# A change to a kernel

A Trainium2 kernel in raw Bass. Each change is traced through the code before it is run; then its result is given, and at the end why.

## The inputs

From the reference program:

~~~python
D_MODEL = 1024
BATCH = 1
SEQ = 512
DEPTH = 2
CHUNK = 64
Q_BLOCK = 128
N_MIXERS = 2
EPS = 1e-6
A_HEADS = 8
A_LAT = 128
IDX_HEADS = 8
IDX_DIM = 64
TOPK_MAX = 256
A_Q_COLS = A_HEADS * A_LAT
A_IN_COLS = A_Q_COLS + A_LAT + IDX_HEADS * IDX_DIM + IDX_DIM + IDX_HEADS
B_HEADS = D_MODEL // 256
B_DK = D_MODEL // B_HEADS
B_DV = 2 * B_DK
B_IN_COLS = 2 * D_MODEL + 2 * (B_HEADS * B_DV)
ROPE_BASE = 10000.0
D_FF = 2816
CONV_W = 3
N_A = (DEPTH + N_MIXERS - 1) // N_MIXERS
N_B = DEPTH // N_MIXERS
DEPTH_2 = 1
SG_WIDTH = 512
SG_GROUPS = 8
SG_GROUP_DIM = SG_WIDTH // SG_GROUPS
CHUNK_2 = 128
CV_WIDTH = 512
CV_KERNEL = 31
SB_HEADS = 8
SB_HEAD_DIM = 64
SB_WIDTH = SB_HEADS * SB_HEAD_DIM
N_BRANCH = 3
FFN_KERNEL = 3
IN_COLS = 2 * SG_WIDTH + 2 * CV_WIDTH + 3 * SB_WIDTH + N_BRANCH * D_MODEL
_drawn_inputs = setup_inputs
def setup_inputs(seed=0):
    out = dict(first_inputs(seed))
    for name, value in second_inputs(seed + 1).items():
        if name != "x":
            out[name + "_2"] = value
    return out
def setup_inputs(seed=0):
    import zlib
    import numpy as np
    out = dict(_drawn_inputs(seed))
    spreads = {}
    factors = {'a_q_g': 8.0,
     'a_k_g': 8.0,
     'b_out_g': 5.248,
     'f_conv_b': 4.351,
     'b_gate_2': 3.345,
     'sg_ln_g_2': 19.452,
     'sg_ln_b_2': 19.006,
     'cv_ln_g_2': 11.814,
     'cv_ln_b_2': 15.373,
     'q_norm_g_2': 61.638,
     'k_norm_g_2': 69.303,
     'sg_b_2': 6.705,
     'ln2_g_2': 5.458,
     'ffn_conv_b_2': 5.713}
    for name, (base, spread) in spreads.items():
        noise = np.random.default_rng([zlib.crc32(name.encode()), seed]).standard_normal(out[name].shape)
        drawn = base * np.exp(spread * noise) if base else spread * noise
        out[name] = __import__('jax').numpy.asarray(drawn.astype(out[name].dtype))
    for name, factor in factors.items():
        out[name] = (out[name] * factor).astype(out[name].dtype)
    return out
~~~

## The kernel

This version passes the check below. Parts that the changes do not touch are left out, as marked.

~~~python
from contextlib import ExitStack
import numpy as np
from itertools import chain
import concourse.bass as bass
from concourse import mybir
F = mybir.dt.float32
R = mybir.dt.float32r
I = mybir.dt.int32
ALU = mybir.AluOpType
ACT = mybir.ActivationFunctionType
AX = mybir.AxisListType
T = 512
# ... lines 13 to 66 left out
    at, out = 0, {}
# ... lines 68 to 72 left out
PARAMS = [("nm0", 8), ("nf0", 8), ("nm1", 8), ("nf1", 8), ("ln1", 8), ("ln2", 8), ("aq", 1), ("ak", 1),
          ("aiq", 1), ("aik", 1), ("bog", 16), ("cvw", 124), ("cvb", 4), ("cvg", 4), ("cvlb", 4),
          ("bgate", 24), ("qn", 1), ("kn", 1)]
PCOL = {}
_c = 0
for _n, _w in PARAMS:
    PCOL[_n] = _c
# ... lines 80 to 93 stand in the diff
    c[:, C_ONE] = 1.0
    rot = np.zeros((128, 1024 + 2048), np.float64)
    ang = np.arange(T, dtype=np.float32)[None, :] * (
        np.float32(1.0) / (np.float32(10000.0) ** (np.arange(0, 256, 2, dtype=np.float32) / np.float32(256))))[:, None]
    rot[:, 0:T] = np.cos(ang.astype(np.float64))
    rot[:, T:2 * T] = np.sin(ang.astype(np.float64))
    d = np.arange(T)[None, :] - np.arange(128)[:, None]
    for h in range(4):
        lg = np.log1p(-(2.0 ** (-5.0 - h)))
        rot[:, 1024 + T * h:1024 + T * (h + 1)] = np.where(d >= 0, np.exp(np.maximum(d, 0) * lg), 0.0) / 16.0
    tril = (f >= p).astype(np.float32)
    return c, rot.astype(np.float32), np.ascontiguousarray(tril)
# ... lines 106 to 110 left out
class Plan:
# ... lines 112 to 119 left out
        self.end = counted.end if counted else {}
        self.slot = counted.slot if counted else {}
        self.uses, self.user, self.begun = {}, {}, set()
        self.free, self.turn, self.longest_free = list(range(8)), 0, False
        self.hi_n = self.lo_n = self.in_n = 0
    def sig(self, name, key=None, by=1):
        n = self.count[name] = self.count.get(name, 0) + by
        self.value[name, key] = n
        return (self.sems[name] if self.sems else None), by
    def at(self, name, key=None):
        return (self.sems[name], self.known[name, key]) if self.sems else (None, 1)
# ... lines 131 to 139 left out
    def sc(self, a, n=T):
        return self.m["SC"][:, a:a + n]
    def con(self, a, n=128, p=128):
        return self.m["CON"][0:p, a:a + n]
# ... lines 144 to 150 left out
    def GF(self, a, n=T):
        return self.m["GF"][:, a:a + n]
# ... lines 153 to 176 left out
    def ps(self, key):
        return self.m["banks"][self.slot["ps", key]]
    def ahead(self, key, early=False):
        return self.index[key] + 1 + (RING if early else LEAD)
def bank(P, e, key, hold=False):
    b = P.free[0] if P.longest_free else min(P.free, key=lambda x: (x - P.turn) % 8)
    P.free.remove(b)
    P.turn = b + 1
    prev = P.user.get(("ps", b))
    P.user["ps", b] = key
    P.slot["ps", key] = b
    if not hold:
        P.free.append(b)
    if prev is not None:
        e.wait_ge(*P.freed("ps", prev))
    return P.m["banks"][b]
def drop(P, key):
    P.free.append(P.slot["ps", key])
# ... lines 195 to 197 left out
        at, w = P.places[P.order[i]]
# ... lines 199 to 208 left out
def hi_to(P, e, n):
    while P.hi_n < min(n, len(P.order)):
        i = P.hi_n
        P.hi_n += 1
        hi, lo, raw = w_parts(P, i)
# ... lines 214 to 216 left out
        e.activation(hi, raw, ACT.Copy).then_inc(*P.sig("w_hi", i))
def lo_to(P, e, n):
    while P.lo_n < min(n, len(P.order)):
        i = P.lo_n
        P.lo_n += 1
        hi, lo, raw = w_parts(P, i)
        e.wait_ge(*P.at("w_hi", i))
        e.tensor_tensor(lo, raw, hi.bitcast(F), ALU.subtract).then_inc(*P.sig("w_lo", i))
def unit(P, e, key, end):
    if key not in P.index:
        P.index[key] = len(P.order)
# ... lines 228 to 232 left out
    P.unit_end[i] = end
# ... lines 234 to 240 left out
def feature(P, e, key, rows, of=None, off=0, ready=None, hold=False):
# ... lines 242 to 248 left out
    t.then_inc(*P.sig("feat", key))
# ... lines 250 to 266 left out
def stat_mm(P, e, name, n, row, src, ready, half=False, first=False):
    b = P.ps((name, "sum"))
    z = P.con(C_H + 14 - row, n) if half else P.con(C_Z + 10 - row, n)
    e.wait_ge(*P.at(*ready))
    for j in range(4):
        t = e.matmul(b[:, j * n:(j + 1) * n], src[:, j * 128:(j + 1) * 128], z, start=first and j == 0, stop=True,
                     skip_group_check=True)
    t.then_inc(*P.sig("stat", (name, row)))
def rows_mm(P, e, name, r):
    b = bank(P, e, (name, "rows"))
    y = P.small(name, 4 * r)[1]
    e.wait_ge(*P.at("rstd", name))
    for j in range(4):
        t = e.matmul(b[0:r, j * 128:(j + 1) * 128], y[:, j * r:(j + 1) * r], P.con(C_ID), start=True, stop=True)
    t.then_inc(*P.sig("rows_mm", name))
def act_rows(P, e, name, r):
    e.wait_ge(*P.at("rows_mm", name))
    e.activation(P.m["ACC"][0:r, :], P.ps((name, "rows"))[0:r, :], ACT.Copy).then_inc(*P.sig("rows", name))
    P.end["ps", (name, "rows")] = ("rows", name)
# ... lines 286 to 295 stand in the diff
    e.wait_ge(*P.at("rstd", name))
    for j in range(4):
        l = y[:, j * r + row:j * r + row + 1].to_broadcast([128, 128])
        t = e.matmul(b[:, j * 128:(j + 1) * 128], l, P.con(C_ID), start=True, stop=True)
    t.then_inc(*P.sig("spread", (name, row)))
# ... lines 301 to 304 left out
def act_scale(P, e, ph, dst):
    e.wait_ge(*P.at("spread", (ph, 0)))
    e.activation(dst, P.ps((ph, "spread", 0)), ACT.Copy).then_inc(*P.sig("scale", ph))
    P.end["ps", (ph, "spread", 0)] = ("scale", ph)
def dve_rstd(P, e, name, r, n, last, norm=None):
# ... lines 310 to 312 left out
    if norm is None:
        e.tensor_scalar(a, src, 1.0 / n, EPS, ALU.mult, ALU.add).then_inc(*P.sig("st", (name, 0)))
    else:
        e.wait_ge(*P.at("norm_eps", norm))
        two = lambda v: v.rearrange("p (j r) -> p j r", j=4)
        e.scalar_tensor_tensor(two(a), two(src), 1.0 / n, P.norm_eps().unsqueeze(2).to_broadcast([128, 4, r]), ALU.mult,
                               ALU.add).then_inc(*P.sig("st", (name, 0)))
# ... lines 320 to 327 left out
    e.tensor_scalar(t, t, -0.5, 1.5, ALU.mult, ALU.add).then_inc(*P.sig("st", (name, 4)))
# ... lines 329 to 338 left out
    e.activation(P.H(k, 0), P.X(k), ACT.Identity, scale=P.par(ph, k)).then_inc(*P.sig("h_hi", (ph, k)))
def act_x_sq(P, e, ph, k, ready):
    if k == 0:
        e.activation(P.m["ACC"][:, :], P.X(0), ACT.Square).then_inc(*P.sig("acc0", ph))
# ... lines 343 to 347 left out
def dve_acc(P, e, ph, k):
# ... lines 349 to 354 left out
    e.tensor_tensor(acc, acc, P.SQ(P.slot_of("SQ", (ph, k))), ALU.add).then_inc(*P.sig("acc", (ph, k)))
    P.end["SQ", (ph, k)] = ("acc", (ph, k))
def dve_x_lo(P, e, ph, k):
    e.wait_ge(*P.at("h_hi", (ph, k)))
    e.scalar_tensor_tensor(P.H(k, 1), P.X(k), P.par(ph, k), P.H(k, 0).bitcast(F), ALU.mult, ALU.subtract).then_inc(
# ... lines 360 to 367 left out
def dve_norm(P, e, ph):
    dve_rstd(P, e, ph, 1, 1024, 0)
    a, y, _ = P.small(ph, 4)
# ... lines 371 to 374 left out
def dve_add_x(P, e, key, m, ready):
    e.wait_ge(*P.at("feat", key))
    if ready:
        e.wait_ge(*P.at(*ready))
    e.tensor_tensor(P.X(m), P.X(m), P.ps(key), ALU.add).then_inc(*P.sig("x", key))
# ... lines 380 to 400 left out
def act_ffn(P, e, L, ph, after, g_end, sc_end):
    fp = P.m["FP"]
    def up(g):
        for p in range(*FFN_GROUPS[g]):
            s = 2 * (p % 2)
            for m, slot in ((p, s), (FT + p, s + 1)):
                key = ("up", L, m)
                if p == 0 and slot == 0:
                    hi_to(P, e, P.ahead(key))
                    act_root(P, e, ph, 1)
                    hi_to(P, e, P.ahead(("up", L, 1)))
                    act_scale(P, e, ph, P.m["ACC"][:, :])
                    hi_to(P, e, P.ahead(("up", L, 1), True))
                    e.wait_ge(*P.at("fp", L))
                    for ev in sc_end:
                        e.wait_ge(*P.at(*ev))
                if p >= 2:
                    e.wait_ge(*P.at(*(("mul", (L, p - 2)) if slot == s else ("g_lo", (L, p - 2)))))
                e.wait_ge(*P.at("f_u", key))
                e.activation(P.sc(slot * T), P.ps(key), ACT.Identity, bias=fp[:, 4 * m + 3:4 * m + 4],
                             scale=fp[:, 4 * m + 2:4 * m + 3]).then_inc(*P.sig("tap2", key))
                hi_to(P, e, P.ahead(key, True) + (1 if p in (1, 2, 3) else 0))
            e.wait_ge(*P.at("conv", ("up", L, p)))
            e.activation(P.sc(s * T), P.sc(s * T), ACT.Silu).then_inc(*P.sig("silu", (L, p)))
            e.wait_ge(*P.at("mul", (L, p)))
            if p == 0 and g_end:
                e.wait_ge(*P.at(*g_end))
            if p == 16:
                e.wait_ge(*P.at("feat", ("dn", L, 0, 7)))
            e.activation(P.G(p % 16 * T), P.sc((s + 1) * T), ACT.Copy).then_inc(*P.sig("g_hi", (L, p)))
    def down(g):
        for m in range(8):
            key = ("dn", L, g, m)
            hi_to(P, e, P.ahead(key))
            if after and g == 2:
                act_x(P, e, after, m, ("x", key))
    up(0)
    up(1)
    down(0)
    up(2)
    down(1)
    down(2)
def dve_ffn(P, e, L, ph, after, sc_end):
    fp = P.m["FP"]
    dve_norm(P, e, ph)
    for ev in sc_end:
        e.wait_ge(*P.at(*ev))
    def up(g):
        for p in range(*FFN_GROUPS[g]):
            s = 2 * (p % 2)
            for m, slot in ((p, s), (FT + p, s + 1)):
                key, c = ("up", L, m), P.sc(slot * T)
                u = P.ps(key)
                e.wait_ge(*P.at("feat", key))
                if m == 0:
                    e.wait_ge(*P.at("scale", ph))
                e.tensor_tensor(u, u, P.m["ACC"][:, :], ALU.mult).then_inc(*P.sig("f_u", key))
                e.wait_ge(*P.at("tap2", key))
                e.scalar_tensor_tensor(c[:, 1:T], u[:, 0:T - 1], fp[:, 4 * m + 1:4 * m + 2], c[:, 1:T], ALU.mult,
                                       ALU.add).then_inc(*P.sig("tap1", key))
                e.wait_ge(*P.at("tap1", key))
                e.scalar_tensor_tensor(c[:, 2:T], u[:, 0:T - 2], fp[:, 4 * m:4 * m + 1], c[:, 2:T], ALU.mult,
                                       ALU.add).then_inc(*P.sig("conv", key))
                P.end["ps", key] = ("conv", key)
            ca, cb = P.sc(s * T), P.sc((s + 1) * T)
            e.wait_ge(*P.at("silu", (L, p)))
            e.wait_ge(*P.at("conv", ("up", L, FT + p)))
            e.tensor_tensor(cb, ca, cb, ALU.mult).then_inc(*P.sig("mul", (L, p)))
            e.wait_ge(*P.at("g_hi", (L, p)))
            e.tensor_tensor(P.G(8192 + p % 16 * T), cb, P.G(p % 16 * T).bitcast(F), ALU.subtract).then_inc(
                *P.sig("g_lo", (L, p)))
    def down(g):
        for m in range(8):
            dve_add_x(P, e, ("dn", L, g, m), m, ("x", ("dn", L, g - 1, m)) if g else None)
            if after and g == 2 and m:
                dve_x(P, e, after, m - 1)
        if after and g == 2:
            dve_x(P, e, after, 7)
    up(0)
    up(1)
    down(0)
    up(2)
    down(1)
    down(2)
# ... lines 485 to 499 left out
def pe_ret(P, e):
# ... lines 501 to 513 left out
    for h in range(4):
        for _ in tokens(P, e, ("bv", h), [("bv", h, u) for u in range(4)]):
# ... lines 516 to 541 left out
        def spread():
# ... lines 543 to 610 left out
                e.activation(P.m["ACC"][:, :], P.ps(("ret", h, 0)), ACT.Square).then_inc(*P.sig("acc0", name))
# ... lines 612 to 638 left out
def dve_ret(P, e, after, sc_end):
# ... lines 640 to 676 left out
    def add(h, mp, z):
# ... lines 678 to 731 left out
            e.tensor_tensor(P.TMP(t), r_sil(P, i), P.ps((name, "spread", 0)), ALU.mult).then_inc(*P.sig("y_norm", (h, i)))
# ... lines 733 to 755 left out
D_GROUPS = [(0, 0, "B"), (2, 0, "A"), (1, 0, "B"), (2, 1, "H"), (3, 0, "A"), (3, 1, "H"), (1, 1, "B"), (0, 1, "A")]
# ... lines 757 to 776 left out
def d_pt(P, k, lo):
    qb, _, place = D_GROUPS[k // 4]
# ... lines 779 to 796 left out
    at = 0
# ... lines 798 to 805 left out
def pe_dsa(P, e):
# ... lines 807 to 847 left out
    def pair(j):
# ... lines 849 to 854 left out
    P.longest_free = True
# ... lines 856 to 862 left out
    def keys():
# ... lines 864 to 880 left out
    def logits(k, qb, h):
        n, c = 128 * (qb + 1), slice(128 * qb, 128 * qb + 128)
        o = bank(P, e, ("lg", k))[:, 0:n]
        if k == 0:
            e.wait_ge(*P.at("k_lo"))
        if qb == (2 if h >= 4 else 0):
            e.wait_ge(*P.at("q_lo", h))
        mm3(e, o, d_q(P, h, 0)[:, c], d_q(P, h, 1)[:, c], d_k(P, 0)[:, 0:n], d_k(P, 1)[:, 0:n], True, True).then_inc(
            *P.sig("logits", k))
# ... lines 890 to 892 left out
        for kt in range(qb + 1):
# ... lines 894 to 904 left out
        for kt in range(qb + 1):
# ... lines 906 to 925 left out
    P.longest_free = False
# ... lines 927 to 929 left out
def act_dsa(P, e, after):
# ... lines 931 to 935 left out
        e.activation(d_iq(P, j, 0), P.ps(u), ACT.Identity, scale=P.par("aiq")).then_inc(*P.sig("ix_hi", j))
# ... lines 937 to 950 left out
        e.activation(d_raw(P, h), P.ps(u), ACT.Identity, scale=P.par("aq")).then_inc(*P.sig("q_raw", h))
# ... lines 952 to 993 left out
    def logits(k, qb, h):
        n, cl = 128 * (qb + 1), d_col(P, k % 4)
        e.wait_ge(*P.at("lg_max", k))
        if k >= 4:
            e.wait_ge(*P.at("p_turn", k - 4))
        e.activation(d_pb(P, k % 4)[:, 0:n], d_ms(P, k % 2)[:, 0:n], ACT.Exp, bias=cl[:, 0:1], scale=-1.0,
                     accum_out=cl[:, 1:2]).then_inc(*P.sig("p_exp", k))
# ... lines 1001 to 1035 left out
def dve_dsa(P, e, after):
    def index_low(j):
        hi, lo, key, par = ((d_iq(P, j, 0), d_iq(P, j, 1), ("aiq", j), P.par("aiq")) if j < 4 else
                            (d_ik(P, 0)[0:64, :], d_ik(P, 1)[0:64, :], ("aik",), P.par("aik")[0:64, :]))
# ... lines 1040 to 1042 left out
        e.scalar_tensor_tensor(lo, src, par, hi.bitcast(F), ALU.mult, ALU.subtract).then_inc(*P.sig("ix_lo", j))
        P.end["ps", key] = ("ix_lo", j)
    def sums(j):
        for qb in (1, 2, 3):
            for z in range(2):
# ... lines 1048 to 1056 left out
                else:
# ... lines 1058 to 1060 left out
                    e.scalar_tensor_tensor(s, r, g, s, ALU.mult, ALU.add).then_inc(*P.sig("ix_sum", (qb, h)))
# ... lines 1062 to 1069 left out
    def score(qb):
        n = 128 * (qb + 1)
        s, d = P.sc(D_SCO[qb], n), P.sc(D_SCO[qb] + 128 * qb, 128)
        if qb == 2:
            e.wait_ge(*P.at("spread", ("ik", 0)))
        e.wait_ge(*P.at("ix_sum", (qb, 7)))
        e.tensor_tensor(s, s, P.ps(("ik", "spread", 0))[:, 0:n], ALU.mult).then_inc(*P.sig("ix_score", qb))
        P.end["ps", ("ik", "spread", 0)] = ("ix_score", qb)
        e.wait_ge(*P.at("ix_score", qb))
        e.tensor_tensor(d, d, P.con(C_ADM), ALU.add).then_inc(*P.sig("tk", (qb, 0, 1)))
    def largest():
        m8 = P.m["SM"][:, 416:424]
        for qb in (2, 1, 3):
# ... lines 1083 to 1085 left out
            for it in range(D_TOPK):
                e.wait_ge(*P.at("tk", (qb, it, 1)))
                e.max(m8, src).then_inc(*P.sig("tk", (qb, it, 0)))
                e.wait_ge(*P.at("tk", (qb, it, 0)))
                e.match_replace(w, m8, src, GONE).then_inc(*P.sig("tk", (qb, it + 1, 1)))
# ... lines 1091 to 1098 left out
        for _ in range(n):
# ... lines 1100 to 1109 left out
    e.tensor_tensor(w, P.ps(("wi",))[:, 0:32].rearrange("p (j h) -> p j h", j=4),
                    P.m["SM"][:, 492:496].unsqueeze(2).to_broadcast([128, 4, 8]), ALU.mult).then_inc(*P.sig("wi", 0))
# ... lines 1112 to 1126 left out
    e.wait_ge(*P.at("spread", ("kst", 0)))
    e.wait_ge(*P.at("raw"))
    e.scalar_tensor_tensor(P.TMP(i), d_ac(P), P.par("ak"), P.ps(("kst", "spread", 0)), ALU.mult, ALU.mult).then_inc(
# ... lines 1130 to 1138 left out
    e.tensor_tensor(tmp.rearrange("p (j c) -> p j c", j=4), P.ps(("ct",)).rearrange("p (j c) -> p j c", j=4),
                    P.m["SM"][:, 492:496].unsqueeze(2).to_broadcast([128, 4, 128]), ALU.mult).then_inc(*P.sig("c_scaled"))
# ... lines 1141 to 1143 left out
    def logits(k, qb, h):
        n, cl = 128 * (qb + 1), d_col(P, k % 4)
        ms = d_ms(P, k % 2)[:, 0:n]
        e.wait_ge(*P.at("logits", k))
        if k >= 2:
            e.wait_ge(*P.at("p_exp", k - 2))
        if k >= 4:
            e.wait_ge(*P.at("p_turn", k - 4))
        if qb and h % 4 == 0:
            e.wait_ge(*P.at("mask", qb))
        if k in (0, 12):
            e.wait_ge(*P.at("negative", "bst" if k else "ast"))
        neg = P.sc(D_WRK[qb], n) if qb else P.con(C_ADM)
        e.tensor_tensor_reduce(ms, P.ps(("lg", k))[:, 0:n], neg, d_root(P, qb, h), 3e38, ALU.add, ALU.min,
                               cl[:, 0:1]).then_inc(*P.sig("lg_max", k))
        P.end["ps", ("lg", k)] = ("lg_max", k)
# ... lines 1160 to 1163 left out
    def low(k, qb, h):
        nk, hh = qb + 1, h % 4
        hi, lo = (d_pt(P, k, z)[:, :, 128 * hh:128 * hh + 128] for z in (0, 1))
        src = P.ps(("tn", k))[:, 0:nk * 128].rearrange("p (k c) -> p k c", k=nk)
        e.wait_ge(*P.at("p_hi", k))
        e.tensor_tensor(lo, src, hi.bitcast(F), ALU.subtract).then_inc(*P.sig("p_lo", k))
        P.end["ps", ("tn", k)] = ("p_lo", k)
    def values(k, qb, h):
# ... lines 1172 to 1174 left out
        hi, lo = (P.G(z * 4096 + 2048 * s, 2048).rearrange("p (h c) -> p h c", h=4)[:, :, c] for z in (0, 1))
        e.wait_ge(*P.at("o_hi", (qb, s)))
        e.tensor_tensor(lo, P.ps(("vl", qb, s)).rearrange("p (h c) -> p h c", h=4), hi.bitcast(F),
                        ALU.subtract).then_inc(*P.sig("o_lo", (qb, s)))
# ... lines 1179 to 1196 left out
def pool_dsa(P, e):
    def cast(key):
        lo_to(P, e, P.ahead(key))
    def query(h):
        e.wait_ge(*P.at("q_hi", h))
        e.tensor_tensor(d_q(P, h, 1), d_raw(P, h), d_q(P, h, 0).bitcast(F), ALU.subtract).then_inc(*P.sig("q_lo", h))
# ... lines 1203 to 1208 left out
    e.tensor_tensor(d_k(P, 1), P.TMP(P.slot_of("TMP", ("k", 0))), d_k(P, 0).bitcast(F), ALU.subtract).then_inc(
# ... lines 1210 to 1212 left out
    e.tensor_tensor(d_c(P, 1), P.TMP(P.slot_of("TMP", ("ct",))), d_c(P, 0).bitcast(F), ALU.subtract).then_inc(
# ... lines 1214 to 1217 left out
    for n in range(D_STEPS):
        k = n - 1
        if 0 <= k < len(D_ITEMS):
# ... lines 1221 to 1224 left out
            e.tensor_scalar(d_dg(P, k % 4), P.con(C_ID), cl[:, 2:3], 1.0, ALU.mult, ALU.mult).then_inc(
# ... lines 1226 to 1236 left out
def c_qq(P, k, lo):
    return P.G(8192 + (k * 2 + lo) * T)
def c_kk(P, k, lo):
    return P.G(12288 + (k * 2 + lo) * T)
def c_vv(P, j):
    return P.GF(2048 + j * T)
def c_mg(P, k, lo):
    return P.G((12288 if k < 4 else 0) + (k % 4 * 2 + lo) * T)
def c_conv(P):
    return P.ps(("conv",))
def c_pre(P, i):
# ... lines 1248 to 1262 stand in the diff
    for _ in range(48 - C_FIRST):
        due += C_STEPS / (46 - C_FIRST)
        out.append(None)
        if due >= 1 and n < C_STEPS:
            due -= 1
            out[-1] = n
            n += 1
    assert n == C_STEPS
    return out
# ... lines 1272 to 1279 stand in the diff
            feature(P, e, ("cp", k), P.hs(), ready=(lambda j: [("h_lo", ("ln1", j))]) if k == 0 else None)
        if k == 0:
            pe_sum(P, e, "ln1")
        if k == 1:
            spread_mm(P, e, "ln1", 1, 0)
        feature(P, e, ("cgl", k), P.hs())
    bank(P, e, ("conv",), True)
    conv_input(0)
    conv_input(1)
    for _ in tokens(P, e, "sv", [("sv", u) for u in range(4)]):
# ... lines 1290 to 1309 left out
    bank(P, e, ("cst", "sum"), True)
    def stat(m):
        stat_mm(P, e, "cst", 16, 2 * m, P.SQ(P.slot_of("SQ", ("c", m))), ("sq", ("c", m)), True, m == 0)
        P.end["SQ", ("c", m)] = ("stat", ("cst", 2 * m))
# ... lines 1314 to 1319 left out
    stat(7)
    drop(P, ("cst", "sum"))
    next(toks)
    rows_mm(P, e, "cst", 16)
    next(toks)
    def pair(i):
        for m in C_PAIRS[2 * i:2 * i + 2]:
            half_spread_mm(P, e, "cst", 16, 2 * m)
    pair(0)
    next(toks)
    next(toks, None)
    pair(1)
    def mean():
        o = bank(P, e, ("cmean",))
        one = P.con(C_ONE, 1).to_broadcast([128, 128])
        for k in range(4):
            e.wait_ge(*P.at("tap", (k, 0)))
            t = e.matmul(o, one, P.sc(k * T), start=k == 0, stop=k == 3)
        t.then_inc(*P.sig("c_mean"))
        drop(P, ("conv",))
# ... lines 1340 to 1377 stand in the diff
        if bi < 2 and (n := next(slots)) is not None:
            attend(n)
        if place[0] in early:
            early[place[0]]()
        place[0] += 1
    for bi, acts, low in ((0, c_ya, "ya_lo"), (1, c_cc, "cc_lo"), (2, c_qq, "o_split")):
        for mp in range(4):
            for m in (2 * mp, 2 * mp + 1):
                half_feature(P, e, ("gate", bi, m), P.hs(), lambda: slot(bi))
# ... lines 1387 to 1393 stand in the diff
    for m in range(8):
        feature(P, e, ("wo2", m), [(c_mg(P, k, 0), c_mg(P, k, 1)) for k in range(8)],
                ready=(lambda k: [("mg_lo", k)]) if m == 0 else None)
def half_feature(P, e, key, rows, mid, at=4):
    for n, _ in enumerate(half_steps(P, e, key, rows, at)):
        if n == 0:
            mid()
def half_steps(P, e, key, rows, *cuts):
    o = bank(P, e, key, True)
    wh, wl = unit(P, e, key, ("feat", key))
    for n, (rh, rl) in enumerate(rows):
        if n in cuts:
            yield
        w = slice(128 * n, 128 * n + 128)
        t = mm3(e, o, wh[:, w], wl[:, w], rh, rl, n == 0, n == len(rows) - 1)
    t.then_inc(*P.sig("feat", key))
# ... lines 1410 to 1413 left out
def act_gated(P, e, after):
# ... lines 1415 to 1423 left out
    cast(("cp", 1))
    act_scale(P, e, "ln1", c_scale(P))
    sigmoid(0)
    cast(("cgl", 1))
    sigmoid(1)
    for u in range(4):
        cast(("sv", u))
    e.wait_ge(*P.at("sw"))
    e.activation(P.G(12288, 1024), c_sg(P, 3 * T + 128, 1024), ACT.Copy).then_inc(*P.sig("sw_hi"))
    for j in range(4):
        e.wait_ge(*P.at("tok", ("sv", 3, j)))
        e.activation(P.ps(("sv", j)), P.ps(("sv", j)), ACT.Gelu_apprx_tanh, scale=P.root(j)).then_inc(*P.sig("sv_gelu", j))
    cast(("su", 0))
    for j in range(4):
# ... lines 1438 to 1441 left out
    for j in range(4):
        e.wait_ge(*P.at("sv_norm", j))
        e.activation(c_qq(P, j, 0), c_gt(P, j), ACT.Copy).then_inc(*P.sig("sv_hi", j))
    for m in range(4):
        e.wait_ge(*P.at("su_in", m))
        e.wait_ge(*P.at("sv_lo", m))
        e.activation(c_gt(P, m), P.ps(("su", m)), ACT.Gelu_apprx_tanh).then_inc(*P.sig("su_gelu", m))
        P.end["ps", ("su", m)] = ("su_gelu", m)
        cast(("su", m + 2) if m < 2 else ("cp", 2) if m == 2 else ("cgl", 2))
    for m in range(4):
        e.wait_ge(*P.at("sg_mul", m))
        e.activation(c_ya(P, m, 0), P.TMP(P.slot_of("TMP", ("sg", m))), ACT.Copy).then_inc(*P.sig("ya_hi", m))
# ... lines 1454 to 1457 left out
    for m in range(8):
# ... lines 1459 to 1465 left out
        e.wait_ge(*P.at("feat", key))
        e.activation(P.X(m), P.ps(key), ACT.Copy).then_inc(*P.sig("cq_raw", m))
# ... lines 1468 to 1473 left out
    def pair(i):
        for m in C_PAIRS[2 * i:2 * i + 2]:
            e.wait_ge(*P.at("cq_n", m))
            e.activation(c_qq(P, m, 0) if m < 4 else c_kk(P, m - 4, 0), P.X(m), ACT.Copy).then_inc(*P.sig("cq_hi", m))
# ... lines 1478 to 1480 left out
    for j in range(4):
        e.wait_ge(*P.at("tok", ("cv", 3, j)))
        e.activation(c_vv(P, j), P.ps(("cv", j)), ACT.Identity, scale=P.root(j)).then_inc(*P.sig("vv", j))
# ... lines 1484 to 1486 left out
    pair(2)
    pair(3)
    def squares():
        for k in range(4):
            e.wait_ge(*P.at("c_centred", k))
            if k == 0:
                e.activation(P.m["ACC"][:, :], P.sc(0), ACT.Square).then_inc(*P.sig("acc0", "cn"))
            else:
                act_square(P, e, ("cn", k), P.sc(k * T), ("c_centred", k))
    def silus():
        for k in range(4):
            e.wait_ge(*P.at("c_normed", k))
            e.activation(P.sc(k * T), P.sc(k * T), ACT.Silu, bias=P.par("cvlb", k)).then_inc(*P.sig("c_silu", k))
            e.wait_ge(*P.at("c_silu", k))
# ... lines 1501 to 1533 stand in the diff
            if away[0]:
                e.preload_act_table_set("natural_log_exp_and_others")
                away[0] = False
            attend(n)
# ... lines 1538 to 1541 left out
    for bi in range(3):
        for mp in range(4):
# ... lines 1544 to 1556 left out
            if bi == 2:
                for z in range(2):
                    m = 2 * mp + z
                    e.wait_ge(*P.at("ma", (2, m)))
                    if m == 4:
                        e.wait_ge(*P.at("feat", ("y", 0, 3, 1)))
                    e.activation(c_mg(P, m, 0), P.X(m), ACT.Copy).then_inc(*P.sig("mg_hi", m))
# ... lines 1564 to 1567 left out
def dve_gated(P, e, after, sc_end):
# ... lines 1569 to 1574 left out
    def taps():
        for k in range(4):
# ... lines 1577 to 1583 left out
            e.tensor_scalar(c, p[:, 30:542], P.par("cvw", 30 * 4 + k), P.par("cvb", k), ALU.mult, ALU.add).then_inc(
                *P.sig("tap", (k, 30)))
            for j in range(29, -1, -1):
                e.wait_ge(*P.at("tap", (k, j + 1)))
                e.scalar_tensor_tensor(c if j else P.sc(k * T), p[:, j:j + T], P.par("cvw", j * 4 + k), c, ALU.mult,
                                       ALU.add).then_inc(*P.sig("tap", (k, j)))
# ... lines 1590 to 1592 left out
        for _ in range(n):
            next(conv, None)
    def conv_input(k):
# ... lines 1596 to 1600 left out
        e.wait_ge(*P.at("feat", ("cgl", k)))
# ... lines 1602 to 1615 left out
    for j in range(4):
# ... lines 1617 to 1622 left out
        e.tensor_scalar(rs, ag[:, 1:2], EPS, None, ALU.add).then_inc(*P.sig("sv_var", j))
    tick(2)
    for j in range(4):
# ... lines 1626 to 1631 left out
        e.scalar_tensor_tensor(o, o, ag[:, 0:1], c_sg(P, 0, T), ALU.subtract, ALU.mult).then_inc(
            *P.sig("sv_st", (j, 3)))
        e.wait_ge(*P.at("sv_st", (j, 3)))
        e.scalar_tensor_tensor(c_gt(P, j), o, rs, c_sg(P, T, T), ALU.mult, ALU.add).then_inc(*P.sig("sv_norm", j))
        P.end["ps", ("sv", j)] = ("sv_norm", j)
    for m in range(4):
        e.wait_ge(*P.at("feat", ("su", m)))
# ... lines 1639 to 1641 left out
    for m in range(4):
# ... lines 1643 to 1645 left out
        for z in range(2):
            e.wait_ge(*P.at("gtg", (m, z)))
            for p in range(2):
# ... lines 1649 to 1651 left out
                e.tensor_tensor(dst, src, bias, ALU.add).then_inc(*P.sig("sg_bias", (m, z, p)))
# ... lines 1653 to 1655 left out
        e.tensor_tensor(tmp, tmp, c_gt(P, m), ALU.mult).then_inc(*P.sig("sg_mul", m))
# ... lines 1657 to 1664 left out
    def pair(i):
        for m in C_PAIRS[2 * i:2 * i + 2]:
            o = P.X(m)
            e.wait_ge(*P.at("spread", ("cst", 2 * m)))
# ... lines 1669 to 1674 left out
    def centre():
        e.wait_ge(*P.at("c_mean"))
        for k in range(4):
            c = P.sc(k * T)
            e.scalar_tensor_tensor(c, P.ps(("cmean",)), -1.0 / 512, c, ALU.mult, ALU.add).then_inc(
# ... lines 1680 to 1685 left out
    def normed():
        e.wait_ge(*P.at("spread", ("cn", 0)))
        for k in range(4):
            c = P.sc(k * T)
            e.scalar_tensor_tensor(c, c, P.par("cvg", k), P.ps(("cn", "spread", 0)), ALU.mult, ALU.mult).then_inc(
                *P.sig("c_normed", k))
# ... lines 1692 to 1729 stand in the diff
            attend(n)
        if place[0] in early:
            early[place[0]]()
        place[0] += 1
    for bi in range(3):
        for mp in range(4):
            for m in (2 * mp, 2 * mp + 1):
                slot(bi)
                key = ("gate", bi, m)
                e.wait_ge(*P.at("feat", key))
# ... lines 1740 to 1746 left out
            for z in range(2):
# ... lines 1748 to 1750 left out
                e.wait_ge(*P.at("feat", key))
                if bi == 0:
                    e.wait_ge(*P.at("cq_lo", m))
                    e.tensor_tensor(P.X(m), g, P.ps(key), ALU.mult).then_inc(*P.sig("gy", (0, m)))
                    P.end["ps", key] = ("gy", (0, m))
                else:
                    e.tensor_tensor(P.ps(key), g, P.ps(key), ALU.mult).then_inc(*P.sig("gy", (bi, m)))
                    e.wait_ge(*P.at("gy", (bi, m)))
                    e.tensor_tensor(P.X(m), P.X(m), P.ps(key), ALU.add).then_inc(*P.sig("ma", (bi, m)))
# ... lines 1760 to 1768 left out
def pool_gated(P, e):
# ... lines 1770 to 1780 left out
    e.tensor_tensor(P.G(13312, 1024), c_sg(P, 3 * T + 128, 1024), P.G(12288, 1024).bitcast(F), ALU.subtract).then_inc(
# ... lines 1782 to 1784 left out
    for j in range(4):
        e.wait_ge(*P.at("sv_hi", j))
        e.tensor_tensor(c_qq(P, j, 1), c_gt(P, j), c_qq(P, j, 0).bitcast(F), ALU.subtract).then_inc(*P.sig("sv_lo", j))
    for key in (("su", 2), ("su", 3), ("cp", 2), ("cgl", 2)):
        cast(key)
    for m in range(4):
        e.wait_ge(*P.at("ya_hi", m))
        e.tensor_tensor(c_ya(P, m, 1), P.TMP(P.slot_of("TMP", ("sg", m))), c_ya(P, m, 0).bitcast(F),
                        ALU.subtract).then_inc(*P.sig("ya_lo", m))
    for key in [("cp", 3), ("cgl", 3)] + [("cqk", m) for m in range(8)] + [("cv", u) for u in range(3)]:
        cast(key)
    def pair(i):
        for m in C_PAIRS[2 * i:2 * i + 2]:
            hi, lo = (c_qq(P, m, z) if m < 4 else c_kk(P, m - 4, z) for z in range(2))
            e.wait_ge(*P.at("cq_hi", m))
            e.tensor_tensor(lo, P.X(m), hi.bitcast(F), ALU.subtract).then_inc(*P.sig("cq_lo", m))
# ... lines 1801 to 1806 left out
    for bi in range(3):
        for mp in range(4):
# ... lines 1809 to 1811 left out
            if (bi, mp) == (0, 2):
                for k in range(4):
                    e.wait_ge(*P.at("cc_hi", k))
                    e.tensor_tensor(c_cc(P, k, 1), P.sc(k * T), c_cc(P, k, 0).bitcast(F), ALU.subtract).then_inc(
                        *P.sig("cc_lo", k))
            if bi == 2:
                for z in range(2):
                    m = 2 * mp + z
                    e.wait_ge(*P.at("mg_hi", m))
                    e.tensor_tensor(c_mg(P, m, 1), P.X(m), c_mg(P, m, 0).bitcast(F), ALU.subtract).then_inc(
# ... lines 1822 to 1824 left out
def pe_program(P, e):
# ... lines 1826 to 1830 left out
    pe_ffn(P, e, 2, "ln2")
def act_program(P, e):
# ... lines 1833 to 1840 left out
    act_dsa(P, e, "nf0")
    act_ffn(P, e, 0, "nf0", "nm1", ("feat", ("aout", 7)), [("p_exp", 31)])
    act_ret(P, e, "nf1", ("feat", ("dn", 0, 2, 7)))
    act_ffn(P, e, 1, "nf1", "ln1", ("feat", ("bout", 3, 3, 1)), [("y_lo", (3, 3))])
# ... lines 1845 to 1851 stand in the diff
    e.tensor_scalar(P.par("aq"), P.par("aq"), float(128 ** -0.5), None, ALU.mult).then_inc(*P.sig("par_q", 1))
    for k in range(8):
        dve_x_lo(P, e, "nm0", k)
    for k in range(1, 8):
        dve_acc(P, e, "nm0", k)
    e.wait_ge(*P.at("con"))
    dve_dsa(P, e, "nf0")
    dve_ffn(P, e, 0, "nf0", "nm1", [("p_turn", 31)])
# ... lines 1860 to 1866 stand in the diff
    pool_dsa(P, e)
    pool_ffn(P, e, 0)
    pool_ret(P, e)
    pool_ffn(P, e, 1)
    pool_gated(P, e)
    pool_ffn(P, e, 2)
def sp_program(P, e):
# ... lines 1874 to 1885 left out
    e.dma_start(P.m["CON"][:, :], P.d["con"]).then_inc(*P.sig("con", None, 16))
    weights(("aiq", 1))
    e.wait_ge(*P.at("ix_lo", 4))
    e.dma_start(P.G(13312, 1024)[64:128, :].bitcast(F), P.G(13312, 1024)[0:64, :].bitcast(F)).then_inc(*P.sig("ik_copy", None, 16))
# ... lines 1890 to 1893 left out
    e.dma_start(P.sc(0, 1024), P.d["rot"][:, 0:1024]).then_inc(*P.sig("rot", None, 16))
    for h in range(4):
        weights(("bqk", 2 * h + 9) if h == 0 else ("bout", h - 1, 0))
        e.wait_ge(*P.at(*(("decay", (h - 1, 3)) if h else ("g_lo", (0, FT - 1)))))
        e.dma_start(P.sc(1024), P.d["rot"][:, 1024 + T * h:1024 + T * (h + 1)]).then_inc(*P.sig("dec", h, 16))
# ... lines 1899 to 1933 left out
               "ACC": sb("ACC", T), "CR": sb("CR", 256, R)}
# ... lines 1935 to 1939 left out
        P = Plan(mem, dram, counted, sems)
# ... lines 1941 to 1946 left out
def layout(inputs):
# ... lines 1948 to 1951 left out
        at, n = places[key]
# ... lines 1953 to 1971 left out
    con, rot, tri = constants()
# ... lines 1973 to 1992 left out
~~~

## The check

Each version is built for the chip and then run in the instruction-level simulator with its race detector on. The run must end, and the outputs must be finite and agree with the reference within bounds. A version can fail by a data race, a semaphore race, a deadlock, NaN or inf, wrong values, a read of memory that it has not written, or a refusal by the build. The simulator fills memory that was never written with NaN and refuses most reads of bytes that still belong to an earlier tile.

## Change 1, to the kernel above

~~~diff
--- before.py
+++ after.py
@@ -80,14 +80,17 @@
     _c += _w
 NPAR = _c
 FPN = 4 * 2 * FT
-C_ID, C_ADM, C_STRICT, C_Z, C_H, C_ONE = 0, 128, 256, 384, 384 + 21, 384 + 21 + 30
-NCON = C_ONE + 1
+C_ID, C_ADM, C_STRICT, C_TRI, C_Z = 0, 128, 256, 384, 512
+C_H, C_ONE, C_ALL = C_Z + 21, C_Z + 51, C_Z + 52
+NCON = C_ALL + 1
 def constants():
     c = np.zeros((128, NCON), np.float32)
     p, f = np.arange(128)[:, None], np.arange(128)[None, :]
     c[:, C_ID:C_ID + 128] = p == f
     c[:, C_ADM:C_ADM + 128] = np.where((f < 64) | (p >= 64), 0.0, NEG)
     c[:, C_STRICT:C_STRICT + 128] = np.where(f < p, 0.0, NEG)
+    c[:, C_TRI:C_TRI + 128] = np.where(p >= f, -1.0, 0.0)
+    c[:, C_ALL] = -1.0
     c[:, C_Z + 10] = 1.0
     c[:64, C_H + 14] = 1.0
     c[64:, C_H + 15] = 1.0
@@ -286,10 +289,8 @@
 def half_spread_mm(P, e, name, r, row):
     b = bank(P, e, (name, "spread", row))
     e.wait_ge(*P.at("rows", name))
-    for z in range(2):
-        l = P.m["CON"][0:r, C_ID + row + z:C_ID + row + z + 1].to_broadcast([r, 64])
-        t = e.matmul(b[64 * z:64 * z + 64, :], l, P.m["ACC"][0:r, :], start=True, stop=True)
-    t.then_inc(*P.sig("spread", (name, row)))
+    l = P.m["CON"][0:r, C_ID + row:C_ID + row + 2].unsqueeze(2).to_broadcast([r, 2, 64])
+    e.matmul(b, l, P.m["ACC"][0:r, :], start=True, stop=True).then_inc(*P.sig("spread", (name, row)))
 def spread_mm(P, e, name, r, row, hold=False):
     b = bank(P, e, (name, "spread", row), hold)
     y = P.small(name, 4 * r)[1]
@@ -1248,15 +1249,19 @@
     return P.sc(2048 + i * 544, 542)
 def c_gt(P, i):
     return P.sc(3136 + i * T)
-def c_b2(P, i, n):
-    return P.sc(4160 + i * T, n)
+def c_soft(P, i, n):
+    return P.sc(2048 + i * T, n)
+def c_drop(P, hd, kt):
+    return P.sc(3072 + 1280 * hd + (768, 384, 128, 0)[kt], T - 128 * kt)
+def c_p(P, k, n):
+    return P.GF(4096 + T * (k % 2), n)
 def c_stats(P, j):
     return [P.m["SM"][:, 436 + 12 * j + a:436 + 12 * j + b] for a, b in ((0, 6), (6, 8), (8, 9), (9, 10))]
 def c_sg(P, a, n):
     return P.m["X"][:, a:a + n]
 C_PAIRS = (0, 4, 1, 5, 2, 6, 3, 7)
-C_ITEMS = [(pair, i, hd) for i in (3, 2, 1, 0) for pair in range(4) for hd in range(2)]
-C_STEPS = len(C_ITEMS) + 3
+C_ITEMS = [(pair, kt, hd) for pair in range(4) for kt in (3, 2, 1, 0) for hd in range(2)]
+C_STEPS = len(C_ITEMS) + 4
 C_FIRST = 5
 def c_slots():
     out, due, n = [None] * C_FIRST, 0.0, 0
@@ -1272,8 +1277,8 @@
 C_SLOT = c_slots()
 def c_stage(n, d):
     if 0 <= n - d < len(C_ITEMS):
-        pair, i, hd = C_ITEMS[n - d]
-        return n - d, pair, i, hd, 128 * (i + 1)
+        pair, kt, hd = C_ITEMS[n - d]
+        return n - d, pair, kt, hd, T - 128 * kt
 def pe_gated(P, e):
     def conv_input(k):
         if k != 2:
@@ -1340,38 +1345,48 @@
     def deviation():
         bank(P, e, ("cn", "sum"))
         stat_mm(P, e, "cn", 1, 0, P.m["ACC"][:, :], ("acc", ("cn", 3)), first=True)
+    def logits(n):
+        heads = []
+        for k, pr, kt, hd, w in (c_stage(n, 0), c_stage(n + 1, 0)):
+            p, keys = slice(64 * hd, 64 * hd + 64), slice(128 * kt, 128 * kt + 128)
+            heads.append((bank(P, e, ("az", k), True)[:, 0:w], [c_kk(P, pr, lo)[p, keys] for lo in range(2)],
+                          [c_qq(P, pr, lo)[p, 128 * kt:T] for lo in range(2)]))
+        if kt == 3:
+            e.wait_ge(*P.at("cq_lo", pr))
+            e.wait_ge(*P.at("cq_lo", 4 + pr))
+        for kl, ql in ((0, 0), (0, 1), (1, 0)):
+            for z, kk, qq in heads:
+                e.matmul(z, kk[kl], qq[ql], start=kl + ql == 0, stop=False)
+        for hd, (z, _, _) in enumerate(heads):
+            e.matmul(z[:, 0:128], P.m["CR"][:, 128:256], P.m["CR"][:, 0:128], start=False, stop=True).then_inc(
+                *P.sig("az", n + hd))
     def attend(n):
         if it := c_stage(n, 3):
-            k, pr, i, hd, w = it
-            o = bank(P, e, ("pv", k))
-            e.wait_ge(*P.at("pt_act" if k % 2 else "pt_dve", k))
-            for kt in range(i + 1):
-                if k == 0:
-                    e.wait_ge(*P.at("vv", kt))
-                t = e.matmul(o[:, 0:128], c_vv(P, kt)[:, 128 * pr:128 * pr + 128],
-                             P.GF(4096 + 512 * (k % 2) + 128 * kt, 128), start=kt == 0, stop=kt == i)
-            t.then_inc(*P.sig("pv", k))
+            k, pr, kt, hd, w = it
+            if kt == 3 and hd == 0:
+                bank(P, e, ("pv", pr), True)
+            if k < 8 and hd == 0:
+                e.wait_ge(*P.at("vv", kt))
+            e.wait_ge(*P.at("a_exp", k))
+            e.matmul(P.ps(("pv", pr))[64 * hd:64 * hd + 64, 128 * kt:T],
+                     c_vv(P, kt)[:, 128 * pr + 64 * hd:128 * pr + 64 * hd + 64], c_p(P, k, w), start=kt == 3, stop=True,
+                     skip_group_check=True).then_inc(*P.sig("pv", k))
+            if kt == 0 and hd == 1:
+                drop(P, ("pv", pr))
         if it := c_stage(n, 2):
-            k, pr, i, hd, w = it
-            o = bank(P, e, ("at", k))
-            e.wait_ge(*P.at("a_exp", k))
-            for kt in range(i + 1):
-                c = slice(128 * kt, 128 * kt + 128)
-                t = e.transpose(o[:, c], c_b2(P, k % 3, w)[:, c], P.con(C_ID))
-            t.then_inc(*P.sig("a_turn", k))
-        if it := c_stage(n, 0):
-            k, pr, i, hd, w = it
-            p, c = slice(64 * hd, 64 * hd + 64), slice(128 * i, 128 * i + 128)
-            o = bank(P, e, ("az", k))
-            if i == 3:
-                e.wait_ge(*P.at("cq_lo", pr))
-                e.wait_ge(*P.at("cq_lo", 4 + pr))
-            z = o[:, 0:w]
-            e.matmul(z, c_qq(P, pr, 0)[p, c], c_kk(P, pr, 0)[p, 0:w], start=True, stop=False)
-            e.matmul(z, c_qq(P, pr, 0)[p, c], c_kk(P, pr, 1)[p, 0:w], start=False, stop=False)
-            e.matmul(z, c_qq(P, pr, 1)[p, c], c_kk(P, pr, 0)[p, 0:w], start=False, stop=False)
-            e.matmul(o[:, 128 * i:w], P.m["CR"][:, 0:128], P.m["CR"][:, 128:256], start=False, stop=True).then_inc(
-                *P.sig("az", k))
+            k, pr, kt, hd, w = it
+            z = P.ps(("az", k))
+            e.wait_ge(*P.at("a_sp", k))
+            t = e.matmul(z[:, 0:w], P.con(C_TRI), c_drop(P, hd, kt), start=False, stop=True, skip_group_check=True)
+            if kt < 3:
+                if kt < 2:
+                    e.wait_ge(*P.at("a_sum", k - 2))
+                t = e.matmul(z[:, 128:w], P.con(C_ALL, 1).to_broadcast([128, 128]), c_drop(P, hd, kt + 1), start=False,
+                             stop=True, skip_group_check=True)
+            t.then_inc(*P.sig("a_tri", k))
+            drop(P, ("az", k))
+        if n % 2 == 0 and n < len(C_ITEMS):
+            logits(n)
     slots, place = iter(C_SLOT), [0]
     early = {0: lambda: pair(2), 1: lambda: pair(3), 2: mean, 8: deviation, 12: lambda: spread_mm(P, e, "cn", 1, 0)}
     def slot(bi):
@@ -1387,7 +1402,7 @@
                 slot(bi)
             for z in range(2):
                 if bi == 2 and mp + z == 0:
-                    e.wait_ge(*P.at("o_split", len(C_ITEMS) - 1))
+                    e.wait_ge(*P.at("o_split", 3))
                 feature(P, e, ("y", bi, mp, z), [(acts(P, k, 0), acts(P, k, 1)) for k in range(4)], of=("y", bi, mp),
                         off=4 * z, ready=(lambda k: [(low, k)]) if bi < 2 and mp + z == 0 else None)
                 slot(bi)
@@ -1501,33 +1516,30 @@
             e.activation(c_cc(P, k, 0), P.sc(k * T), ACT.Copy).then_inc(*P.sig("cc_hi", k))
     early = {4: squares, 9: lambda: act_root(P, e, "cn", 1), 16: silus}
     def attend(n):
-        if it := c_stage(n, 3):
-            k, pr, i, hd, w = it
-            p, c = slice(64 * hd, 64 * hd + 64), slice(128 * i, 128 * i + 128)
-            e.wait_ge(*P.at("pv", k))
-            e.activation(c_qq(P, pr, 0)[p, c], P.ps(("pv", k))[p, 0:128], ACT.Copy).then_inc(*P.sig("o_hi2", k))
-        if it := c_stage(n, 2):
-            k, pr, i, hd, w = it
-            if k % 2:
-                e.wait_ge(*P.at("a_turn", k))
-                e.activation(P.GF(4096 + 512, w), P.ps(("at", k))[:, 0:w], ACT.Copy).then_inc(*P.sig("pt_act", k))
-                P.end["ps", ("at", k)] = ("pt_act", k)
-        if it := c_stage(n, 0):
-            k, pr, i, hd, w = it
-            u = c_gt(P, k % 2)[:, 0:w]
+        if it := c_stage(n, 1):
+            k, pr, kt, hd, w = it
+            u = c_soft(P, k % 2, w)
             if k % 2 == 0:
                 if k >= 2:
-                    e.wait_ge(*P.at("a_arg", k - 2))
+                    e.wait_ge(*P.at("a_sp", k - 2))
                 e.wait_ge(*P.at("az", k))
                 e.activation(u, P.ps(("az", k))[:, 0:w], ACT.Abs).then_inc(*P.sig("a_abs", k))
             e.wait_ge(*P.at("a_abs" if k % 2 == 0 else "a_abs_dve", k))
             e.activation(u, u, ACT.Exp, scale=-1.0).then_inc(*P.sig("a_e", k))
             e.wait_ge(*P.at("a_e", k))
             e.activation(u, u, ACT.Ln, bias=1.0).then_inc(*P.sig("a_ln", k))
-        if it := c_stage(n, 1):
-            k, pr, i, hd, w = it
-            e.wait_ge(*P.at("a_arg", k))
-            e.activation(c_b2(P, k % 3, w), c_b2(P, k % 3, w), ACT.Exp).then_inc(*P.sig("a_exp", k))
+        if it := c_stage(n, 2):
+            k, pr, kt, hd, w = it
+            if k >= 2:
+                e.wait_ge(*P.at("pv", k - 2))
+            e.wait_ge(*P.at("a_tri", k))
+            e.activation(c_p(P, k, w), P.ps(("az", k))[:, 0:w], ACT.Exp).then_inc(*P.sig("a_exp", k))
+            P.end["ps", ("az", k)] = ("a_exp", k)
+        if it := c_stage(n, 4):
+            k, pr, kt, hd, w = it
+            if kt == 0 and hd == 1:
+                e.wait_ge(*P.at("pv", k))
+                e.activation(c_qq(P, pr, 0), P.ps(("pv", pr)), ACT.Copy).then_inc(*P.sig("o_hi2", pr))
     slots, away, place = iter(C_SLOT), [True], [0]
     def slot(bi):
         if bi < 2 and (n := next(slots)) is not None:
@@ -1692,38 +1704,29 @@
         P.end["ps", ("cn", "spread", 0)] = ("c_normed", 3)
     early = {3: centre, 5: sums, 9: lambda: dve_rstd(P, e, "cn", 1, 512, 0), 12: normed}
     def attend(n):
-        if it := c_stage(n, 2):
-            k, pr, i, hd, w = it
-            if k % 2 == 0:
-                e.wait_ge(*P.at("a_turn", k))
-                if k >= 2:
-                    e.wait_ge(*P.at("pv", k - 2))
-                e.tensor_copy(P.GF(4096, w), P.ps(("at", k))[:, 0:w]).then_inc(*P.sig("pt_dve", k))
-                P.end["ps", ("at", k)] = ("pt_dve", k)
-        if it := c_stage(n, 3):
-            k, pr, i, hd, w = it
-            p, c = slice(64 * hd, 64 * hd + 64), slice(128 * i, 128 * i + 128)
-            e.wait_ge(*P.at("o_hi2", k))
-            e.tensor_tensor(c_qq(P, pr, 1)[p, c], P.ps(("pv", k))[p, 0:128], c_qq(P, pr, 0)[p, c].bitcast(F),
-                            ALU.subtract).then_inc(*P.sig("o_split", k))
-            P.end["ps", ("pv", k)] = ("o_split", k)
-        if it := c_stage(n, 0):
-            k, pr, i, hd, w = it
-            z, u, v = P.ps(("az", k))[:, 0:w], c_gt(P, k % 2)[:, 0:w], c_b2(P, k % 3, w)
+        if it := c_stage(n, 1):
+            k, pr, kt, hd, w = it
+            z, u = P.ps(("az", k))[:, 0:w], c_soft(P, k % 2, w)
             if k % 2:
                 e.wait_ge(*P.at("az", k))
                 e.tensor_scalar(u.bitcast(I), z.bitcast(I), 0x7fffffff, None, ALU.bitwise_and).then_inc(
                     *P.sig("a_abs_dve", k))
             e.wait_ge(*P.at("a_ln", k))
-            if k >= 3:
-                e.wait_ge(*P.at("a_turn", k - 3))
-            e.scalar_tensor_tensor(v, z, 0.0, u, ALU.max, ALU.add).then_inc(*P.sig("a_sp", k))
-            e.wait_ge(*P.at("a_sp", k))
-            e.tensor_tensor_scan(u[:, ::-1], v[:, ::-1], z[:, ::-1], 0.0, ALU.add, ALU.bypass).then_inc(
-                *P.sig("a_scan", k))
-            e.wait_ge(*P.at("a_scan", k))
-            e.tensor_tensor(v, z, u, ALU.subtract).then_inc(*P.sig("a_arg", k))
-            P.end["ps", ("az", k)] = ("a_arg", k)
+            if k >= 8:
+                e.wait_ge(*P.at("a_tri", k - 6 if kt else k - 8))
+            e.scalar_tensor_tensor(c_drop(P, hd, kt), z, 0.0, u, ALU.max, ALU.add).then_inc(*P.sig("a_sp", k))
+        if (it := c_stage(n, 3)) and it[2] in (1, 2):
+            k, pr, kt, hd, w = it
+            late, rest = c_drop(P, hd, kt)[:, 128:w], c_drop(P, hd, kt + 1)
+            e.wait_ge(*P.at("a_tri", k))
+            e.tensor_tensor(late, late, rest, ALU.add).then_inc(*P.sig("a_sum", k))
+        if it := c_stage(n, 4):
+            k, pr, kt, hd, w = it
+            if kt == 0 and hd == 1:
+                e.wait_ge(*P.at("o_hi2", pr))
+                e.tensor_tensor(c_qq(P, pr, 1), P.ps(("pv", pr)), c_qq(P, pr, 0).bitcast(F), ALU.subtract).then_inc(
+                    *P.sig("o_split", pr))
+                P.end["ps", ("pv", pr)] = ("o_split", pr)
     slots, place = iter(C_SLOT), [0]
     def slot(bi):
         if bi < 2 and (n := next(slots)) is not None:
@@ -1845,7 +1848,7 @@
     for o, s in ((0, C_ID), (128, C_STRICT)):
         e.activation(P.m["CR"][:, o:o + 128], P.con(s), ACT.Copy).then_inc(*P.sig("cr", o))
     act_gated(P, e, "ln2")
-    act_ffn(P, e, 2, "ln2", None, ("feat", ("wo2", 7)), [("cc_lo", 3), ("a_turn", 31)])
+    act_ffn(P, e, 2, "ln2", None, ("feat", ("wo2", 7)), [("cc_lo", 3), ("a_tri", 31)])
 def dve_program(P, e):
     e.wait_ge(*P.at("par"))
     e.tensor_scalar(P.par("qn"), P.par("qn"), 0.125, None, ALU.mult).then_inc(*P.sig("par_q", 0))
@@ -1860,7 +1863,7 @@
     dve_ret(P, e, "nf1", [])
     dve_ffn(P, e, 1, "nf1", "ln1", [])
     dve_gated(P, e, "ln2", [("g_lo", (1, FT - 1))])
-    dve_ffn(P, e, 2, "ln2", None, [("cc_lo", 3), ("a_turn", 31)])
+    dve_ffn(P, e, 2, "ln2", None, [("cc_lo", 3), ("a_tri", 31)])
 def pool_program(P, e):
     lo_to(P, e, LEAD)
     e.wait_ge(*P.at("con"))
~~~

### Trace

1. Hunks in order.
- Constants: CON gains C_TRI (384..511) and C_ALL (564); C_Z moves to 512, C_H to 533, C_ONE to 563; NCON is 565.
- `half_spread_mm`: two 64-column matmuls become one with a [r, 2, 64] stationary view.
- Helpers: `c_b2` goes; `c_soft`, `c_drop`, `c_p` arrive in SC and GF. C_ITEMS is now (pair, kt, hd), with 35 changed to C_STEPS = 36.
- `c_stage`: width is T - 128*kt.
- PE `attend`: logits in pairs in held `az` banks, triangular matmuls, one held `pv` bank per pair; semaphores az, a_tri, pv.
- PE final wait: `o_split` 3.
- ACT `attend`: stages 1, 2, 4; a_abs, a_e, a_ln, a_exp, o_hi2.
- DVE `attend`: stages 1, 3, 4; a_abs_dve, a_sp, a_sum, o_split.
- The FFN end events become `a_tri` 31.

2. Constants. `stat_mm` reads `C_H + 14 - row` with n = 16: row 0 ends at C_H+30 = C_ONE, exclusive; row 14 starts at C_H. The C_Z window is 21 wide, as before. CON grows by 129 x 4 = 516 bytes per partition; the total cannot be formed from the printed lines.

3. `half_spread_mm`. The view picks identity columns row and row+1, each repeated 64 times, giving 128 stationary columns. Output partitions 0..63 receive ACC row `row`, 64..127 the next. This equals the two removed products.

4. Mathematics. `z` is [key, query]. The mask matmul gives STRICT[query, key], 0 where key < query. TRI is -1 where p >= f, so output row m loses the sum over keys p >= m, matching the old reversed scan. For kt = 2 the rest is drop(3); for kt = 1, `a_sum` k-2 has added drop(3) to drop(2); for kt = 0, drop(1) holds all later blocks. Masked scores give max 0 plus ln(1) = 0. The values agree.

5. PSUM bits. `start=kl + ql == 0` clears the bank and writes columns 0:w; the later matmuls have start=False and address only those columns. By the Trainium skill's PSUM page they add where the bit is set. The bank stays held until `drop(P, ("az", k))`, so no other start comes between. The two heads use separate banks, which satisfies the row-tile warning. In `pv`, heads write different quadrants and kt = 3 is a start on columns 384:512 only; kt = 2 then adds on 384:512 and overwrites 256:384, where the bits are clear. That closes.

6. Cross-engine steps. PE step n waits `a_sp` n-2, produced by DVE at step n-1. ACT at step n, stage 1, needs az(n-1), issued at PE step n-1 or n-2. ACT stage 2 needs a_tri(n-2), from PE step n. PE stage 3 needs a_exp(n-3), from ACT step n-1. DVE `a_sum` needs a_tri(n-3), from PE step n-1. These direct waits close. Among the remaining waits are those inside `bank`, `e.wait_ge(*P.freed("ps", prev))`. Could one ask for an event that lies behind the same PE step?

7. The critical event: `pv` of pair 0 is dropped at PE step 10 (k = 7, stage 3), but its end is `o_split` 0, issued by DVE at step 11 (stage 4). That waits `o_hi2` 0, issued by ACT at step 11, after ACT's stage 1 for k = 10 (waits `az` 10) and stage 2 for k = 9 (waits `a_tri` 9). So any PE allocation taking this bank between that drop and the end of step 11's stage 2 blocks. The bank choice must be counted.

8. Places. 48 slots give six per mp: mid gate, after gate, mid gate, after gate, after y0, after y1. `due` grows by 36/41 = 0.878 from index 5. Steps 0..6 fall on places 6..12, place 13 is empty, and steps 7..13 fall on places 14..20. Early allocations: the spread banks of `pair(2)` at 0 and `pair(3)` at 1, cmean at 2 (drops conv), cn sum at 8, cn spread at 12.

9. Does the unknown starting turn matter? At place 6 conv is dropped and no visible holder remains, so numbering from the gate bank of (0, 2) is only a rotation. The release of a gate bank is in left-out lines; it is taken to follow its feature. `feature` is taken as one bank, not held.

10. Places 6 to 11, turn 0 at the start:
- Gate 2 takes 0; step 0: az0 = 1, az1 = 2; the gate is freed.
- Place 8: gate 3 takes 3; step 2 drops az0, az2 = 4, az3 = 5; deviation takes 6.
- Place 9, step 3: pv0 = 7, held; az1 dropped.
- Place 10: y0 = 0; step 4 drops az2, az4 = 1, az5 = 2.
- Place 11: y1 = 3; step 5 drops az3 (5).

11. Places 12 to 17:
- Gate 4 takes 4; step 6 drops az4 (1), az6 = 5, az7 = 6; the cn spread skips held 7 and takes 0.
- Place 14: gate 5 takes 1; step 7 drops az5 (2).
- Place 15, step 8: drops az6 (5), az8 = 2, az9 = 3.
- Place 16: y0 = 4; step 9 drops az7 (6).
- Place 17: y1 = 5; turn is 6. Step 10: stage 3 issues pv k = 7 and `drop(P, ("pv", pr))` frees 7; stage 2 drops az8; `logits(10)` takes az10 = 6, then az11 = 7.
Bank 7's previous user is ("pv", 0), so PE waits for `o_split` 0.

12. In `logits`, both `bank` calls stand in the loop that fills `heads`, before any matmul. PE is therefore stopped before az 10 is issued. ACT at step 11 meets stage 1 first: k = 10 is even, so `e.wait_ge(*P.at("az", k))` never passes. ACT never reaches stage 4, `o_hi2` 0 is never issued, and DVE cannot issue `o_split` 0. DVE itself also stops at `a_ln` 10. The cycle is PE, ACT, DVE, PE.

13. Could `o_hi2` 0 come earlier? ACT issues it only under `c_stage(n, 4)`, so n = 11 for k = 7. Queues run in program order, so no timing frees it.

14. Remaining places. `c_drop` of head 0 spans SC 3072..4351 and head 1 4352..5631, disjoint from `c_soft` 2048..3071. Reuse: for kt = 3 the new write waits `a_tri` k-8, yet the last reader of drop(3) is item kt = 2 of the previous pair, k-6, and its `a_sum`. PE's `a_tri` of later items, observed earlier, covers it. `c_p` reuse waits `pv` k-2.

15. Weighing. The bank cycle at step 10 holds on every schedule, provided the left-out gate release and `feature` allocation are as taken in step 9. Nothing earlier was found to fail. The forecast is a hang in the gated block at the second pair's logits.

Verdict before the run: it deadlocks (chance of passing: 14 in 100).

### Result

The version was refused by the build.

~~~text
AssertionError: matmul: the stationary operand (lhsT) lowers to [[565, 16], [1, 2], [0, 64]], which must be a [K, M] pattern with exactly one free dimension (got 3 dims including the partition dim); slice or rearrange lhsT so its free dims merge (the compiler back end: "RHS AP can only have one free dimension")
  line 1833, in pe_program: pe_gated(P, e)
  line 1333, in pe_gated: pair(0)
  line 1332, in pair: half_spread_mm(P, e, "cst", 16, 2 * m)
  line 293, in half_spread_mm: e.matmul(b, l, P.m["ACC"][0:r, :], start=True, stop=True).then_inc(*P.sig("spread", (name, row)))
~~~

## Trying a fix

The build refuses the stationary operand of the single matmul in `half_spread_mm`, reached from `pair(0)` for "cst". Its pattern is [[565, 16], [1, 2], [0, 64]]: 565 is NCON, the row of CON; 16 is r; [1, 2] are the identity columns row and row + 1; [0, 64] repeats each. The line with `.unsqueeze(2).to_broadcast([r, 2, 64])` sets it off. Steps 1 and 0 cannot merge into one free dimension, and the operand may have only one. A repair has to give output partitions 0..63 ACC row `row` and 64..127 the next through one-dimensional operands. Selector columns stored ready-made for eight row pairs would add 1024 columns to CON; two matmuls, each repeating one column 64 times, need none. The other printed new stationary operands, C_TRI, the C_ALL broadcast, and the c_kk, CR and c_vv slices, have one free dimension.

~~~diff
--- before.py
+++ after.py
@@ -290,6 +290,8 @@
     b = bank(P, e, (name, "spread", row))
     e.wait_ge(*P.at("rows", name))
-    l = P.m["CON"][0:r, C_ID + row:C_ID + row + 2].unsqueeze(2).to_broadcast([r, 2, 64])
-    e.matmul(b, l, P.m["ACC"][0:r, :], start=True, stop=True).then_inc(*P.sig("spread", (name, row)))
+    for z in range(2):
+        l = P.m["CON"][0:r, C_ID + row + z:C_ID + row + z + 1].to_broadcast([r, 64])
+        t = e.matmul(b[64 * z:64 * z + 64, :], l, P.m["ACC"][0:r, :], start=True, stop=True)
+    t.then_inc(*P.sig("spread", (name, row)))
 def spread_mm(P, e, name, r, row, hold=False):
     b = bank(P, e, (name, "spread", row), hold)
~~~

Each stationary operand is now [[565, 16], [0, 64]], the form that passed before with another row length. The two outputs lie in different quadrants, and one increment on the last matmul keeps the count. The refusal should go. It hid the rest of the build and the run: steps 11 and 12 count a bank cycle at the second pair's logits, likely real since it rests on left-out lines, and CON's added 516 bytes per partition remain. Failure is therefore more likely than a pass. Chance of passing: 27 in 100.

The patched version failed with a data race.

~~~text
RaceCondition: Single-core race (core 0)
WRITE(SC) without proper synchronization with prior op READ(SC) which is DVE instruction #1318, but this WRITE is only synchronized with DVE instructions through #1317.
Prior Instruction I-17048 : DVE TensorScalarPtr wait:S[s_a_ln]>=4 out=[dt.float32@SC_set+4480:[[5888, 128], [1, 256]]] in=[dt.float32@ps2_set:[[512, 128], [1, 256]], 0, dt.float32@SC_set+2560:[[5888, 128], [1, 256]]] op0=AluOpType.max reverse0=False op1=AluOpType.add reverse1=False apply_transpose=False is_tensor_scalar_addr=False is_scalar_tensor_tensor=True is_tensor_tensor_scan=False negate_second_output=False  update:S[s_a_sp]++1
[cut]
~~~

### A second try, on top of the first

The refusal is gone; the build passes and a race that it hid shows. The prior op, DVE #1318, writes SC+4480 over 256 columns and reads SC+2560: this is `a_sp` 3, with `c_drop` of head 1, kt 2, and `c_soft(P, 1, 256)`. The message is cut before the writer. By the code it is very likely `a_abs_dve` 5, which overwrites `c_soft(P, 1, 384)`. It waits only `az` 5, behind `a_sp` 2; `a_ln` 4 shows DVE no more than `a_abs_dve` 3, likely #1317. The even items wait `a_sp` k-2 on ACT; the odd ones need the same wait on DVE. The bank cycle of steps 10 to 12 is still ahead: `pv` is dropped before `logits(10)`, yet `o_split` 0 follows `az` 10. Dropping it last in step 8*pr+11, which has no logits, breaks it.

~~~diff
--- before.py
+++ after.py
@@ -1374,6 +1374,4 @@
                      c_vv(P, kt)[:, 128 * pr + 64 * hd:128 * pr + 64 * hd + 64], c_p(P, k, w), start=kt == 3, stop=True,
                      skip_group_check=True).then_inc(*P.sig("pv", k))
-            if kt == 0 and hd == 1:
-                drop(P, ("pv", pr))
         if it := c_stage(n, 2):
             k, pr, kt, hd, w = it
@@ -1390,4 +1388,6 @@
         if n % 2 == 0 and n < len(C_ITEMS):
             logits(n)
+        if (it := c_stage(n, 4)) and it[2:4] == (0, 1):
+            drop(P, ("pv", it[1]))
     slots, place = iter(C_SLOT), [0]
     early = {0: lambda: pair(2), 1: lambda: pair(3), 2: mean, 8: deviation, 12: lambda: spread_mm(P, e, "cn", 1, 0)}
@@ -1712,4 +1712,6 @@
             if k % 2:
                 e.wait_ge(*P.at("az", k))
+                if k >= 3:
+                    e.wait_ge(*P.at("a_sp", k - 2))
                 e.tensor_scalar(u.bitcast(I), z.bitcast(I), 0x7fffffff, None, ALU.bitwise_and).then_inc(
                     *P.sig("a_abs_dve", k))
~~~

`a_sp` k-2 is issued two items earlier on DVE, so the new wait closes the reuse of `c_soft` and adds no cycle. `o_split` pr then needs az up to 8*pr+10, `pv` 8*pr+7 and `a_tri` 8*pr+9, all issued before the drop. At step 11 two pv banks, three az banks and a gate bank are held: six of eight. The last drop falls at n = 35, within C_STEPS. Later reuses of `c_drop` look covered through `az`; left-out lines and bounds remain the risk. Chance of passing: 71 in 100.

The patched version passed the check.

The patched version passed, but was not run on a chip. The patch cures the refusal and the race, and gives up one part of the change: the fusion of the two spread matmuls. The last run tested the `a_sp` wait and the later `drop` together, so neither is proven alone. That the bank cycle "is still ahead" was stated flatly, though it rests on left-out lines: the release of the gate banks and the bank that `feature` takes. No other place to mend shows.

## Why change 1 failed

The refusal: a matmul's `lhsT` must have one free dimension, and this rule comes from the builder's message. Two free dims such as these, with counts 2 and 64, merge only if the outer step equals the inner count times the inner step. Here that product is 0 and the outer step is 1. Before the change each matmul broadcast a single column.

The race: the message is cut before the writer, so that it is the odd-item write on DVE is read from the code. On the vector engine the check wants an overwrite of a buffer ordered by a wait or an explicit drain after the engine's own earlier read. Program order was not taken as enough. Before the change the same odd-item write stood behind the waits `P.at("a_sp", k)` and `P.at("a_scan", k)` of the item before it. Those came later in the queue than the read of item k-2, and so covered it. The change removed both with the scan and put nothing in their place for the odd items.

On a chip. The build refuses this version, so no program exists and nothing reaches a chip.

The trace in hindsight. Step 3 fell short. It found, rightly, the values equal to "the two removed products" and stopped there, as if any view with 128 elements per partition were legal as weights. The two matmuls it replaced, each with a plain `[r, 64]` broadcast, were a hint that the operand form matters.

Step 14 missed the second fault. It placed `c_soft` apart from `c_drop`, but did not ask what orders one odd item's write to `c_soft` after the read two items before. It also misread one wait, without effect on the result. In `P.at("a_tri", k - 6 if kt else k - 8)` the k-8 form is for kt = 0 only. For kt = 3 the wait is on `a_tri` k-6, the very item that step 14 names as the last reader of drop(3) on the tensor engine.

Steps 10 to 13 named a bank deadlock at step 10. No run tested it: the build stopped the failing version, and the first patched one was stopped by the race, very likely at item 5. The patched version does not have that ordering. That the failing version would have hung is likely, not shown. Had it been certain, the refusal at `pair(0)` would still have come first.

To carry over. When several matmuls are fused by giving `lhsT` a broadcast view, write out the [step, count] pairs and check that the free dims merge into one. Equal values do not make the operand legal. When a change removes waits, check what else they ordered, reuse on the same engine included.
